# A change to a kernel

A Trainium2 kernel in raw Bass. Each change is traced through the code before it is run; then its result is given, and at the end why.

## The inputs

From the reference program:

~~~python
D_MODEL = 1024
BATCH = 1
SEQ = 1024
DEPTH = 1
ATTN_HEADS = 8
KV_HEADS = 2
HEAD_DIM = 64
ATTN_WIDTH = ATTN_HEADS * HEAD_DIM
KV_WIDTH = KV_HEADS * HEAD_DIM
CONV_CHANNELS = D_MODEL - ATTN_WIDTH
MIX_WIDTH = ATTN_WIDTH + CONV_CHANNELS
IN_WIDTH = ATTN_WIDTH + 2 * KV_WIDTH + 2 * CONV_CHANNELS
CONV_KERNEL = 31
WINDOW = 128
BLOCK = 128
ROPE_THETA = 10000.0
PEER_HEADS = 8
N_KEYS = 128
N_EXPERTS = N_KEYS * N_KEYS
PEER_QDIM = 256
PEER_TOPK = 16
PEER_BLOCK = 128
EPS = 1e-6
NEG = -1e30
kernel_name = "hymba_conformer_swa_peer_block"
_drawn_inputs = setup_inputs
def setup_inputs(seed: int = 0) -> dict:
    key = jax.random.key(seed)
    ks = jax.random.split(key, 20)
    f32 = jnp.float32
    L = DEPTH
    def gain(k, n):
        return (1.0 + 0.02 * jax.random.normal(k, (L, n), f32))
    return {
        "x": jax.random.normal(ks[0], (BATCH, SEQ, D_MODEL), f32),
        "norm_mix_g": gain(ks[1], D_MODEL),
        "w_in": jax.random.normal(ks[2], (L, D_MODEL, IN_WIDTH), f32) * D_MODEL ** -0.5,
        "conv_w": jax.random.normal(ks[3], (L, CONV_KERNEL, CONV_CHANNELS), f32) * CONV_KERNEL ** -0.5,
        "conv_b": 0.02 * jax.random.normal(ks[4], (L, CONV_CHANNELS), f32),
        "conv_ln_g": gain(ks[5], CONV_CHANNELS),
        "conv_ln_b": 0.02 * jax.random.normal(ks[6], (L, CONV_CHANNELS), f32),
        "attn_sinks": 0.5 * jax.random.normal(ks[7], (L, ATTN_HEADS), f32),
        "attn_out_g": gain(ks[8], ATTN_WIDTH),
        "conv_out_g": gain(ks[9], CONV_CHANNELS),
        "w_out": jax.random.normal(ks[10], (L, MIX_WIDTH, D_MODEL), f32) * (0.5 * MIX_WIDTH ** -0.5),
        "norm_ffn_g": gain(ks[11], D_MODEL),
        "peer_w_q": jax.random.normal(ks[12], (L, D_MODEL, PEER_HEADS * PEER_QDIM), f32) * D_MODEL ** -0.5,
        "peer_sub_keys": jax.random.normal(ks[13], (L, PEER_HEADS, 2, N_KEYS, PEER_QDIM // 2), f32) * (PEER_QDIM // 2) ** -0.5,
        "peer_u": jax.random.normal(ks[14], (L, N_EXPERTS, D_MODEL), f32) * D_MODEL ** -0.5,
        "peer_v": jax.random.normal(ks[15], (L, N_EXPERTS, D_MODEL), f32) * 0.5,
        "final_norm_g": (1.0 + 0.02 * jax.random.normal(ks[16], (D_MODEL,), f32)),
    }
def setup_inputs(seed=0):
    import zlib
    import numpy as np
    out = dict(_drawn_inputs(seed))
    spreads = {}
    factors = {'conv_ln_b': 2.792,
     'attn_sinks': 8.0,
     'attn_out_g': 2.986,
     'conv_out_g': 2.864,
     'final_norm_g': 2.86}
    for name, (base, spread) in spreads.items():
        noise = np.random.default_rng([zlib.crc32(name.encode()), seed]).standard_normal(out[name].shape)
        drawn = base * np.exp(spread * noise) if base else spread * noise
        out[name] = __import__('jax').numpy.asarray(drawn.astype(out[name].dtype))
    for name, factor in factors.items():
        out[name] = (out[name] * factor).astype(out[name].dtype)
    return out
~~~

## The kernel

This version passes the check below. Parts that the changes do not touch are left out, as marked.

~~~python
from contextlib import ExitStack
import concourse.bass as bass
from concourse import mybir
P = 128
D = 1024
T = 1024
DK = D // P
NT = T // P
HEADS, KVH, HD = 8, 2, 64
GQ = HEADS // KVH
CONV = 512
CC = CONV // P
TAPS = 31
# ... lines 14 to 17 left out
EPS = 1e-6
NEG = -1e30
LOWEST = -3.0e38
HALF = T // 2
HT = HALF // P
SUB = 32
HOT = 8
# ... lines 25 to 33 left out
PT = HT - 1
HSLOTS = 4
# ... lines 36 to 39 left out
NB = NKEY // 4
WIDTH = 4 * P
# ... lines 42 to 55 left out
VALUE_GROUPS = 28
TICKS = GC + 8
SHARES = (3, 3, 3, 3, 9, 2, 2, 2, 3, 3, 3, 3)
GROUP_SHARES = sum(SHARES)
AHEAD = 6
VS = 7
USLOTS = 3
# ... lines 63 to 76 stand in the diff
G_EPS = CW + CC * TAPS
G_PI = G_EPS + 1
G_END = G_PI + 1
F32 = mybir.dt.float32
F32R = mybir.dt.float32r
U32 = mybir.dt.uint32
# ... lines 83 to 85 left out
AX = mybir.AxisListType
# ... lines 87 to 109 left out
def decoder_block(nc, x, xT, w_in, w_out, w_q, keysT, uT, uX, u_tab, v_tab, ffn_g, consts, params, final_g, out):
    gates = nc.dram_tensor("gates", (NG, P, HALF // SUB, GC, SUB), F32, kind="Internal").ap()
    hidden = nc.dram_tensor("hidden", (PT * P, PITCH), F32, kind="Internal").ap()
# ... lines 113 to 118 left out
    early = ExitStack()
    def sb(name, shape, dt=F32, where=ctx):
        return where.enter_context(nc.sbuf_tensor(name, shape, dt))
    def at(offset, name, shape, dt=F32):
        with ExitStack() as there:
            if offset:
                there.enter_context(nc.sbuf_tensor(f"below_{name}", [P, offset // 4], F32))
            return there.enter_context(nc.sbuf_tensor(name, shape, dt))
    def sem(name):
        return ctx.enter_context(nc.semaphore(name))
    with ctx:
        con = sb("con", [P, C_COS])
        par = sb("par", [P, G_END])
        small = sb("small", [P, 64])
        iota2 = sb("iota2", [P, NKEY, 2], BF16)
        acc = sb("acc", [P, NT, D], where=early)
        ident = con[:, C_ID:C_ID + P]
        ones = con[:, C_ONE:C_ONE + P]
        iota = con[:, C_IOTA:C_IOTA + P]
        hnT = sb("hnT", [P, DK, T], where=early)
        rope = sb("rope", [P, 2, T], where=early)
        wide = sb("wide", [P, DK, T], where=early)
        wbuf = sb("wbuf", [P, 4, DK, P], where=early)
        ubuf = sb("ubuf", [P, CC, T + TAPS - 1], where=early)
        tmp = sb("tmp", [P, 2, T], where=early)
        tmp2 = sb("tmp2", [P, T], where=early)
        rb = sb("rb", [P, T], where=early)
# ... lines 146 to 152 stand in the diff
        early.close()
        o_all = acc[:, HT:NT, :].rearrange("p n (e d) -> p (n e) d", e=2)
        HN, MID = 32768, 65536
        wql = at(MID, "wql", [P, 2, DK, P], F32R)
        keys = at(MID + 8192, "keys", [P, HP, NKEY])
        qc = at(MID + 16384, "qc", [P, 2, T])
# ... lines 159 to 161 left out
        xh = [at(MID + 40960, "xh0", [P, DK, HALF], F32R), at(MID + 90592, "xh1", [P, DK, HALF], F32R)]
        xl = [at(MID + 57344, "xl0", [P, DK, HALF], F32R), at(MID + 106976, "xl1", [P, DK, HALF], F32R)]
# ... lines 164 to 208 left out
        ps = ctx.enter_context(nc.psum_tensor("ps", [P, 8, 512], F32))
        def candidate_sums(i):
            st = s16[:, i, :, :].rearrange("p (h s) k -> p h s k", s=2)
            return [(cand[:, :, a0 * TOPK:a0 * TOPK + na * nb].rearrange("p h (a b) -> p h a b", a=na),
                     st[:, :, 0, a0:a0 + na].unsqueeze(3).to_broadcast([P, PH, na, nb]),
                     st[:, :, 1, 0:nb].unsqueeze(2).to_broadcast([P, PH, na, nb]))
# ... lines 215 to 217 left out
        def bank2(b):
            return ps[:, b:b + 2, :].rearrange("p b n -> p (b n)")
        consts_in, rope_in, params_in = sem("consts_in"), sem("rope_in"), sem("params_in")
        xT_in = [sem(f"xT_in{k}") for k in range(DK)]
        x_in = [sem("x_in0"), sem("x_in1")]
        w_in_slot = [sem(f"w_in_slot{k}") for k in range(4)]
        wq_in_slot = [sem(f"wq_in_slot{k}") for k in range(2)]
# ... lines 225 to 234 stand in the diff
        ao_root, ao_rec, ao_scaled, ao_t, ao_mixed, at_ready, at_added = sems(
            "ao_root ao_rec ao_scaled ao_t ao_mixed at_ready at_added")
        wo_ready, h_ready, h_root, h_rec, h_scaled, h_t, hnT_ready = sems(
            "wo_ready h_ready h_root h_rec h_scaled h_t hnT_ready")
        q_ready, q_copied, ks_ready, ks_free, wqh_ready, wql_ready = sems("q_ready q_copied ks_ready ks_free wqh_ready wql_ready")
        xraw_in = [sem(f"xraw_in{r}") for r in range(QB)]
        hx_ready, lx_ready, x_used, h1_ready, h1_free = sems("hx_ready lx_ready x_used h1_ready h1_free")
        hst_out = [sem(f"hst_out{n}") for n in range(HSLOTS)]
        best_ready, exp_ready, sel_ready, selT_ps, selT_ready = sems("best_ready exp_ready sel_ready selT_ps selT_ready")
        ids_ready = sem("ids_ready")
        el_in = [sem(f"el_in{k}") for k in range(VALUES_IN)]
        xt_in, xt_ready, dot_read, dot_done, hlast_out = sems("xt_in xt_ready dot_read dot_done hlast_out")
        u_got = [sem(f"u_got{k}") for k in range(US)]
        act_ready, wA_ready = sems("act_ready wA_ready")
        x_out, x_back = sems("x_out x_back")
        rows_out, rows_in = sem("rows_out"), [sem("rows_in0"), sem("rows_in1")]
        v_got = [sem(f"v_got{k}") for k in range(VS)]
        cb_done, a_done = sems("cb_done a_done")
        hot_eq, hot_plain, hot_scaled, gp_ready, gp_free = sems("hot_eq hot_plain hot_scaled gp_ready gp_free")
        gates_out = [sem("gates_out0"), sem("gates_out1")]
        xh_ready, xl_ready = sem("xh_ready"), sem("xl_ready")
        u_in = [sem(f"u_in{k}") for k in range(2)]
        v_in = [sem(f"v_in{k}") for k in range(GC)]
        g_in = sem("g_in")
        uh_ready, ul_ready, vh_ready, vl_ready = sems("uh_ready ul_ready vh_ready vl_ready")
        hp_ready, gelu_ready, w_ready, wh_ready, wl_ready = sems("hp_ready gelu_ready w_ready wh_ready wl_ready")
        op_ready, op_free = sems("op_ready op_free")
        f_root, f_ready, fg_in = sems("f_root f_ready fg_in")
        f_out = sem("f_out")
# ... lines 264 to 286 stand in the diff
            def load_wq(m):
                if m >= 2:
                    sp.wait_ge(wql_ready, m - 1)
                sp.dma_start(wqbuf[:, m % 2, :, :], w_q[m]).then_inc(wq_in_slot[m % 2], 16)
            def load_x(Q):
                if Q >= QB:
# ... lines 293 to 299 left out
            def store_hidden(B):
                for n in range(PT):
                    e = B * PT + n
                    sp.wait_ge(h1_free, e + 1)
                    dst = hidden[n * P:(n + 1) * P, B * WIDTH:(B + 1) * WIDTH]
                    if B == NB - 1:
                        sp.dma_start(dst, hlast[:, n, :]).then_inc(hlast_out, 16)
                    else:
                        sp.dma_start(dst, hst[:, e % HSLOTS, :]).then_inc(hst_out[e % HSLOTS], 16)
# ... lines 309 to 318 left out
            sp.dma_start(h_rows[:, :, :], acc[:, :, :]).then_inc(rows_out, 16)
            for Q in range(QB, QB + 3):
                load_x(Q)
            for B in range(NB):
# ... lines 323 to 340 left out
                if B == hot_quarter(HT * BLOCKS - 1) // QB + 1:
                    for b in range(2):
                        sp.wait_ge(gates_out[b], 16 * (HALF // SUB // 2))
# ... lines 344 to 347 left out
            def load_rows(half):
                if half == 0:
                    sp.wait_ge(hlast_out, 16 * PT)
                sp.dma_start(acc[:, half * HT:(half + 1) * HT, :],
                             h_rows[:, half * HT:(half + 1) * HT, :]).then_inc(rows_in[half], 16)
# ... lines 353 to 375 left out
            for n in range(NT):
                sp.wait_ge(f_ready, n + 1)
                sp.dma_start(out[n * P:(n + 1) * P, :], acc[:, n, :]).then_inc(f_out, 16)
            sp.wait_ge(f_out, 16 * NT)
        @block.gpsimd
        def _(pool):
            nc.gpsimd.memset(ubuf[:, :, 0:TAPS - 1], 0.0)
# ... lines 383 to 391 stand in the diff
                                        par[:, B_CONV + c:B_CONV + c + 1], ALU.mult, ALU.add)
                for k in range(1, TAPS):
                    nc.gpsimd.tensor_scalar(tap[:, k % 2, :], ubuf[:, c, k:k + T],
                                            par[:, CW + c * TAPS + k:CW + c * TAPS + k + 1], 0.0, ALU.mult, ALU.add)
                    pool.drain()
                    nc.gpsimd.tensor_tensor(y, y, tap[:, k % 2, :], ALU.add)
                pool.drain()
                pool.sem_inc(conv_pool, 1)
            for m in range(HP):
                pool.wait_ge(wqh_ready, m + 1)
                nc.gpsimd.tensor_tensor(wql[:, m % 2, :, :], wqbuf[:, m % 2, :, :], wqh[:, m % 2, :, :].bitcast(F32),
                                        ALU.subtract).then_inc(wql_ready, 1)
            def scale_hot(n):
# ... lines 405 to 408 left out
                nc.gpsimd.tensor_tensor(hot[:, b % ROWS, 1, :, :].rearrange("p (c e) k -> p c e k", e=2),
                                        marks[:, b % RAW, 1, :, :, :].rearrange("p c k e -> p c e k"),
                                        gate.unsqueeze(3).to_broadcast([P, HOT // 2, 2, NKEY]),
                                        ALU.mult).then_inc(hot_scaled, 1)
            def gather_value(q):
# ... lines 414 to 421 left out
                nc.gpsimd.indirect_dma_start(
                    out=hsel[:, n, k:k + 1], out_offset=None, in_=hidden_items,
                    in_offset=bass.IndirectOffsetOnAxis(ap=idsE[:, n, k:k + 1], axis=0)).then_inc(el_in[c % VALUES_IN], 16)
            def gather_dot(k):
# ... lines 426 to 432 left out
                nc.gpsimd.indirect_dma_start(
                    out=uring[k % US][:, :], out_offset=None, in_=u_rows,
                    in_offset=bass.IndirectOffsetOnAxis(ap=idsA[:, 0, k:k + 1], axis=0)).then_inc(u_got[k % US], 16)
            def gather_row(q):
# ... lines 437 to 443 left out
                nc.gpsimd.indirect_dma_start(
                    out=vring[q % VS][:, :], out_offset=None, in_=v_rows,
                    in_offset=bass.IndirectOffsetOnAxis(ap=idsA[:, n, k:k + 1], axis=0)).then_inc(v_got[q % VS], 16)
            pool.sem_inc(hot_scaled, RAW)
# ... lines 448 to 462 left out
            for step in range(NG * TICKS):
# ... lines 464 to 467 left out
                while rows < rows_end or values < values_end:
                    if rows < rows_end:
                        gather_row(rows)
                        rows += 1
                    if values < values_end:
                        gather_value(values)
# ... lines 474 to 520 stand in the diff
                act.drain()
            for s in range(NS + 1):
                if s < NS:
                    probs(s)
                if s:
                    act.wait_ge(pt_ready, s)
# ... lines 527 to 534 stand in the diff
            out_squares(NT - 1)
            nc.scalar.activation(small[:, 8:16], small[:, 0:8], ACT.Sqrt, bias=par[:, G_EPS:G_PI],
                                 scale=1.0 / 512).then_inc(ao_root, 1)
            def scale_out(n):
                nc.scalar.mul(o_all[:, n, :], o_all[:, n, :], small[:, 16 + n:17 + n]).then_inc(ao_scaled, 1)
            act.wait_ge(ao_rec, 1)
# ... lines 541 to 543 left out
            nc.scalar.mul(rb[:, :], bank2(0), 1.0 / CONV).then_inc(ln_stat, 1)
            for n in range(4, NT):
                scale_out(n)
            def squares(c, k, waits):
# ... lines 548 to 550 left out
                nc.scalar.activation(tmp[:, k % 2, :], hnT[:, 4 + c, :], ACT.Square).then_inc(ln_sq, 1)
            for c in range(CC):
                squares(c, c, c + 1)
            act.wait_ge(ln_used, CC)
            nc.scalar.activation(rb[:, :], bank2(0), ACT.Sqrt, bias=par[:, G_EPS:G_PI], scale=1.0 / CONV).then_inc(ln_stat, 1)
            for c in range(CC):
                act.wait_ge(ln_y, CC + c + 1)
# ... lines 558 to 560 left out
                if CC + c >= 2:
                    act.wait_ge(ln_used, CC + c - 1)
                nc.scalar.activation(tmp[:, c % 2, :], y, ACT.Square).then_inc(ln_sq, 1)
            act.wait_ge(ln_used, 2 * CC)
            nc.scalar.activation(rb[:, :], bank2(0), ACT.Sqrt, bias=par[:, G_EPS:G_PI], scale=1.0 / CONV).then_inc(ln_stat, 1)
            def root(n):
# ... lines 567 to 569 left out
                nc.scalar.activation(small[:, 32 + n:33 + n], small[:, 24 + n:25 + n], ACT.Sqrt,
                                     bias=par[:, G_EPS:G_PI], scale=1.0 / D).then_inc(h_root, 1)
# ... lines 572 to 617 left out
            def evict(B, n):
# ... lines 619 to 622 left out
                dst = hlast[:, n, :] if B == NB - 1 else hst[:, e % HSLOTS, :]
# ... lines 624 to 632 left out
            def gather(n):
# ... lines 634 to 637 left out
                for e in range(HQ):
                    t0 = b * HOT % SUB + e * 4
# ... lines 640 to 698 left out
            def group(g, first=False, last=False):
                for c in range(GC):
# ... lines 701 to 708 left out
                    nc.scalar.copy(vh[:, c, :], v_raw[:, c % VR, :]).then_inc(vh_ready, 1)
# ... lines 710 to 712 left out
                    nc.scalar.activation(hg[:, c % 2, :], ps[:, c % 2, :], ACT.Gelu).then_inc(gelu_ready, 1)
                    act.wait_ge(w_ready, n + 1)
                    nc.scalar.copy(wh[:, c, :], hg[:, c % 2, :]).then_inc(wh_ready, 1)
# ... lines 716 to 721 left out
            def final_root(n0, n1):
                nc.scalar.activation(small[:, 8 + n0:8 + n1], small[:, n0:n1], ACT.Sqrt, bias=par[:, G_EPS:G_PI],
                                     scale=1.0 / D).then_inc(f_root, 1)
# ... lines 725 to 730 left out
            for n in range(HT):
                final_squares(n)
            final_root(0, HT)
            for t in range(HT):
                act.wait_ge(op_free, (NG - 1) * 8 + HT + t + 1)
                final_squares(HT + t)
# ... lines 737 to 784 stand in the diff
                mask = con[:, C_MASK0:C_MASK0 + 2 * P] if n == 0 else con[:, C_MASK:C_MASK + 2 * P]
                sink = par[:, SINK + g * GQ:SINK + (g + 1) * GQ]
                dve.wait_ge(sc_ready, s + 1)
# ... lines 788 to 808 stand in the diff
                    o_all[:, n, g * 256:(g + 1) * 256].rearrange("p (j d) -> p j d", j=GQ),
                    ps[:, out_bank(s), 0:256].rearrange("p (j d) -> p j d", j=GQ),
                    att[:, b, 5, :].unsqueeze(2).to_broadcast([P, GQ, HD]), ALU.mult).then_inc(o_done, 1)
            for s in range(NS + 2):
                if s < NS:
# ... lines 814 to 827 stand in the diff
                    hnT[:, 0:4, n * P:(n + 1) * P], ps[:, 2 + n % 2, :].rearrange("p (m t) -> p m t", m=4),
                    par[:, G_ATT:G_ATT + 4].unsqueeze(2).to_broadcast([P, 4, P]), ALU.mult).then_inc(ao_mixed, 1)
            def add_attention(n):
                dve.wait_ge(x_in[n // HT], 16)
                dve.wait_ge(at_ready, n + 1)
                nc.vector.tensor_tensor(acc[:, n, :], acc[:, n, :], bank2(4 + 2 * (n % 2)), ALU.add).then_inc(at_added, 1)
            dve.wait_ge(ao_root, 1)
            nc.vector.reciprocal(small[:, 16:24], small[:, 8:16]).then_inc(ao_rec, 1)
            dve.wait_ge(ln_stat, 1)
            for c in range(CC):
                y = hnT[:, 4 + c, :]
                nc.vector.tensor_tensor(y, y, rb[:, :], ALU.subtract).then_inc(ln_y, 1)
# ... lines 840 to 844 left out
            for c in range(CC):
                y = hnT[:, 4 + c, :]
                nc.vector.tensor_tensor(y, y, rb[:, :], ALU.mult).then_inc(ln_y, 1)
# ... lines 848 to 852 left out
            for c in range(CC):
                y = hnT[:, 4 + c, :]
                nc.vector.scalar_tensor_tensor(out=y, in0=y, scalar=par[:, G_CONV + c:G_CONV + c + 1], in1=rb[:, :],
                                               op0=ALU.mult, op1=ALU.mult).then_inc(ln_y, 1)
            for n in range(3, NT):
                add_attention(n)
            def normed(n):
                dve.wait_ge(h_t, n + 1)
                nc.vector.tensor_tensor(
                    hnT[:, :, n * P:(n + 1) * P], bank2(4 + 2 * (n % 2)).rearrange("p (m t) -> p m t", m=DK),
                    par[:, G_FFN:G_FFN + DK].unsqueeze(2).to_broadcast([P, DK, P]), ALU.mult).then_inc(hnT_ready, 1)
            def low_x(half, k):
                dve.wait_ge(xh_ready, half * DK + k + 1)
# ... lines 866 to 1052 left out
            def dot(k):
                dve.wait_ge(u_got[k % US], 16 * (k // US + 1))
                row = uring[k % US][:, :]
                nc.vector.scalar_tensor_tensor(out=row, in0=row, scalar=1.0, in1=bank2(6), op0=ALU.mult, op1=ALU.mult,
                                               accum_out=hsel[:, 0, k:k + 1]).then_inc(dot_read, 1)
# ... lines 1058 to 1083 left out
            def group(g, last=False):
# ... lines 1085 to 1087 left out
                for c in range(GC):
# ... lines 1089 to 1092 left out
                    nc.vector.tensor_tensor(vl[:, c, :], v_raw[:, c % VR, :], vh[:, c, :].bitcast(F32),
                                            ALU.subtract).then_inc(vl_ready, 1)
# ... lines 1095 to 1097 left out
                    nc.vector.tensor_tensor(hg[:, c % 2, :].rearrange("p (s t) -> p s t", t=SUB),
                                            hg[:, c % 2, :].rearrange("p (s t) -> p s t", t=SUB),
                                            gt[:, :, c, :], ALU.mult).then_inc(w_ready, 1)
                    rows(c)
                    dve.wait_ge(wh_ready, m + 1)
                    nc.vector.tensor_tensor(wl[:, c, :], hg[:, c % 2, :], wh[:, c, :].bitcast(F32),
                                            ALU.subtract).then_inc(wl_ready, 1)
                for k in range(8):
# ... lines 1106 to 1109 left out
                    dst = acc[:, HT + k % HT, (k // HT) * 512:(k // HT + 1) * 512]
                    nc.vector.tensor_tensor(dst, dst, ps[:, 2 + k % 4, :], ALU.add).then_inc(op_free, 1)
# ... lines 1112 to 1114 left out
            def final_tiles(n0, n1, roots):
                dve.wait_ge(f_root, roots)
                nc.vector.reciprocal(small[:, 16 + n0:16 + n1], small[:, 8 + n0:8 + n1])
                dve.drain()
                for n in range(n0, n1):
                    nc.vector.scalar_tensor_tensor(out=acc[:, n, :], in0=acc[:, n, :], scalar=small[:, 16 + n:17 + n],
                                                   in1=fg[:, :], op0=ALU.mult, op1=ALU.mult).then_inc(f_ready, 1)
# ... lines 1122 to 1124 left out
                final_tiles(n, n + 1, n - HT + 2)
        @block.tensor
        def _(pe):
            mm = nc.tensor.matmul
            pe.wait_ge(consts_in, 16)
            def sum_rows(bank, src, k, n):
# ... lines 1131 to 1187 stand in the diff
                pe.wait_ge(p_ready, s + 1)
                if s:
                    pe.wait_ge(pt_copied, s)
                for j in range(2 * GQ):
                    last = nc.tensor.transpose(ps[:, 4 + j // 4, (j % 4) * P:(j % 4 + 1) * P],
                                               sm[:, s % 3, j // 2, (j % 2) * P:(j % 2 + 1) * P], ident)
                last.then_inc(pt_ready, 1)
# ... lines 1195 to 1234 stand in the diff
            def turn_out(n):
                pe.wait_ge(ao_scaled, n + 1)
                if n >= 2:
                    pe.wait_ge(ao_mixed, n - 1)
                for m in range(4):
                    last = nc.tensor.transpose(ps[:, 2 + n % 2, m * P:(m + 1) * P], o_all[:, n, m * P:(m + 1) * P], ident)
                last.then_inc(ao_t, 1)
            def mix(n, bank, m0, ready):
                for hb in range(2):
                    for m in range(m0, m0 + 4):
                        last = mm(ps[:, bank + hb, :], hnT[:, m, n * P:(n + 1) * P],
                                  wide[:, m, hb * 512:(hb + 1) * 512], start=m == m0, stop=m == m0 + 3)
# ... lines 1247 to 1252 left out
            def sum_squares(r):
                for c in range(CC):
                    pe.wait_ge(ln_sq, r * CC + c + 1)
                    sum_rows(0, tmp[:, c % 2, :], c, CC).then_inc(ln_used, 1)
# ... lines 1257 to 1286 left out
            def key_scores(m):
                for half in range(2):
# ... lines 1289 to 1291 left out
                    for n in range(HT):
                        t0 = half * HALF + n * P
# ... lines 1294 to 1333 left out
            def hidden_quarter(Q):
                B, quarter = divmod(Q, QB)
                pe.wait_ge(lx_ready, Q + 1)
                for n in range(PT):
                    e, t0 = B * PT + n, (n + 1) * P
# ... lines 1339 to 1399 left out
def constants():
# ... lines 1401 to 1405 left out
    half = HD // 2
# ... lines 1407 to 1413 left out
    inv = (10000.0 ** (-np.arange(half) / half)).astype(np.float32)
    ang = np.arange(T, dtype=np.float32)[None, :] * inv[:, None]
    con[:, C_COS:C_COS + T] = np.tile(np.cos(ang.astype(np.float64)), (P // half, 1))
    con[:, C_SIN:C_SIN + T] = np.tile(np.sin(ang.astype(np.float64)), (P // half, 1))
    return con
def kernel(**inputs):
    import numpy as np
    import concourse.bacc as bacc
    from concourse.bass_utils import run_bass_kernel_spmd
    a = {k: np.asarray(inputs[k]) for k in _INS}
    def rows(m):
        return m.reshape(m.shape[0] // P, P, -1).transpose(1, 0, 2)
    def cols(v):
        return v.reshape(-1, P).T
    x = a["x"].reshape(T, D)
# ... lines 1429 to 1435 stand in the diff
    uT = a["peer_u"][0].reshape(NKEY, P, DK, P).transpose(0, 3, 2, 1).reshape(NKEY, P, D)
    uX = a["peer_u"][0].reshape(NB, WIDTH, DK, P).transpose(0, 3, 2, 1)
    u_tab = a["peer_u"][0].reshape(NKEY, P, D)
    v_tab = a["peer_v"][0].reshape(NKEY, P, D)
    conv_w = a["conv_w"][0].T.reshape(CC, P, TAPS).transpose(1, 0, 2).reshape(P, CC * TAPS)
    params = np.concatenate(
        [cols(a["norm_mix_g"][0]), cols(a["norm_ffn_g"][0]), cols(a["attn_out_g"][0]), cols(a["conv_out_g"][0]),
         cols(a["conv_b"][0]), cols(a["conv_ln_g"][0]), cols(a["conv_ln_b"][0]),
         np.tile(a["attn_sinks"][0][None, :], (P, 1)), conv_w, np.full((P, 1), EPS, np.float32),
         PITCH * np.arange(P, dtype=np.float32)[:, None]], axis=1)
    data = {"x": x, "xT": rows(np.ascontiguousarray(x.T)), "w_in": w_blocks, "w_out": rows(a["w_out"][0]), "w_q": w_q,
# ... lines 1447 to 1458 left out
~~~

## The check

Each version is built for the chip and then run in the instruction-level simulator with its race detector on. The run must end, and the outputs must be finite and agree with the reference within bounds. A version can fail by a data race, a semaphore race, a deadlock, NaN or inf, wrong values, a read of memory that it has not written, or a refusal by the build. The simulator fills memory that was never written with NaN and refuses most reads of bytes that still belong to an earlier tile. The race detector takes semaphore waits and drains, with what follows from them, as order. Queue order serves between TensorE's matmuls and transposes, except in the row-tile case below; on another engine it does not order a compute instruction's write after an earlier compute instruction's read, whatever the distance. It also counts as data races, when nothing orders them, two engines on one PSUM bank and 32-partition quadrant, reads included; two matmuls from different row tiles of one tiling mode into one bank and quadrant; and two Pool instructions in which different Q7 cores both read or both write the same 16 partitions, the cores being counted from each operand's start partition. A wait on an engine's compute instruction covers its earlier compute instructions. Most reads of SBUF or PSUM bytes last written under another tensor's name are refused, padding included.

## Change 1, to the kernel above

~~~diff
--- before.py
+++ after.py
@@ -63,14 +63,13 @@
 VR = 2
 PER_GROUP = P // (NG // HT)
 DOT_CHUNKS = P // PER_GROUP
-CH_GATE = (0, 2, 10, 12)
-CH_K, CH_V, CH_Q = 4, 5, 6
+CH_GATE = (0, 2, 7, 5)
+CH_K, CH_Q, CH_V = 4, 9, 13
 NCH = 14
-NCH_ALONE = 12
-LAST_C = CC - 1
-CONV_STEP = 9
-CONV_TAPS = 5
-TAPS_BETWEEN = (12, 8, 4, 4, 2)
+GATE_BLOCKS = (0, 1, 2, 3, 5, 6, 7, 8)
+DVE_CHUNKS = (1, 3, 2)
+def pair_of(blk):
+    return 2 * blk if blk < 3 else 2 * ((blk - 3) % 2)
 C_ID, C_ONE, C_IOTA, C_ROT, C_MASK0, C_MASK, C_COS, C_SIN = 0, 128, 256, 384, 512, 768, 1024, 2048
 C_END = 3072
 G_MIX, G_FFN, G_ATT, G_CONV, B_CONV, LN_G, LN_B, SINK, CW = 0, 8, 16, 20, 24, 28, 32, 36, 44
@@ -146,7 +145,7 @@
         qT = sb("qT", [P, GQ, T], where=early)
         kT = sb("kT", [P, P + T], where=early)
         vv = sb("vv", [P, NT + 1, P], where=early)
-        sm = sb("sm", [P, 3, GQ, 2 * P], where=early)
+        sm = sb("sm", [P, 3, GQ, 2 * P + 4], where=early)
         pT = sb("pT", [P, 2 * GQ, P], where=early)
         att = sb("att", [P, 4, 6, GQ], where=early)
         tap = sb("tap", [P, 2, T], where=early)
@@ -225,10 +224,12 @@
         wout_in, keys_in = sem("wout_in"), sem("keys_in")
         def sems(names):
             return [sem(n) for n in names.split()]
-        pads_ready, sq_ready, sq_used, rms_root, hn_ready = sems("pads_ready sq_ready sq_used rms_root hn_ready")
-        proj_ready = sem("proj_ready")
-        raw_ready, rot_ready, rope_done, v_copied = sems("raw_ready rot_ready rope_done v_copied")
-        gate_out, conv_dve, conv_pool, part_ready, part_out = sems("gate_out conv_dve conv_pool part_ready part_out")
+        pads_ready, xg_ready, sq_upper, rms_root = sems("pads_ready xg_ready sq_upper rms_root")
+        diag_ready, rb_ps, rb_ready = sems("diag_ready rb_ps rb_ready")
+        proj_ready, gate_taken = sems("proj_ready gate_taken")
+        raw_ready, cos_done, rot_ready, rope_done, v_copied = sems("raw_ready cos_done rot_ready rope_done v_copied")
+        gate_out, conv_dve, conv_pool = sems("gate_out conv_dve conv_pool")
+        x_early = sem("x_early")
         ln_sum, ln_stat, ln_y, ln_sq, ln_used = sems("ln_sum ln_stat ln_y ln_sq ln_used")
         sc_ready, sm_ready, sc_free, p_ready, pt_ready, pt_copied, o_ready, o_done = sems(
             "sc_ready sm_ready sc_free p_ready pt_ready pt_copied o_ready o_done")
@@ -264,23 +265,25 @@
         block = ctx.enter_context(nc.Block())
         STEPS = [(n, g) for n in range(NT) for g in range(KVH)]
         NS = len(STEPS)
-        PART_STEPS = 9
         def out_bank(s):
-            return 7 if s >= PART_STEPS and s % 2 else 6
+            return 6 + s % 2
         @block.sync
         def _(sp):
             sp.dma_start(con[:, :], consts[:, 0:C_COS]).then_inc(consts_in, 16)
             sp.dma_start(par[:, :], params).then_inc(params_in, 16)
+            sp.dma_start(wbuf[:, 0, :, :], w_in[0]).then_inc(w_in_slot[0], 16)
             for k in range(DK):
                 sp.dma_start(wide[:, k, :], xT[:, k, :]).then_inc(xT_in[k], 16)
-            for c in range(4):
+            sp.dma_start(wbuf[:, 1, :, :], w_in[1]).then_inc(w_in_slot[1], 16)
+            sp.dma_start(acc[:, 0:HT, :], x[0:HALF, :].rearrange("(n p) d -> p n d", p=P)).then_inc(x_in[0], 16)
+            sp.dma_start(acc[:, HT:NT, :], x[HALF:T, :].rearrange("(n p) d -> p n d", p=P)).then_inc(x_early, 16)
+            for c in range(2, 4):
                 sp.dma_start(wbuf[:, c, :, :], w_in[c]).then_inc(w_in_slot[c], 16)
             sp.dma_start(rope[:, :, :], consts[:, C_COS:C_END].rearrange("p (s t) -> p s t", s=2)).then_inc(rope_in, 16)
             for c in range(4, NCH):
                 sp.wait_ge(proj_ready, c - 3)
                 sp.dma_start(wbuf[:, c % 4, :, :], w_in[c]).then_inc(w_in_slot[c % 4], 16)
-            sp.dma_start(acc[:, 0:HT, :], x[0:HALF, :].rearrange("(n p) d -> p n d", p=P)).then_inc(x_in[0], 16)
-            sp.wait_ge(part_ready, 4)
+            sp.wait_ge(proj_ready, NCH)
             sp.dma_start(wide[:, :, :], w_out).then_inc(wout_in, 16)
             sp.wait_ge(ao_t, NT)
             sp.dma_start(acc[:, HT:NT, :], x[HALF:T, :].rearrange("(n p) d -> p n d", p=P)).then_inc(x_in[1], 16)
@@ -383,9 +386,9 @@
             nc.gpsimd.memset(kT[:, 0:P], 0.0)
             nc.gpsimd.memset(vv[:, 0, :], 0.0).then_inc(pads_ready, 1)
             pool.wait_ge(pads_ready, 1)
-            for c in (0, 2):
+            for c in (0,):
                 u, y = ubuf[:, c, TAPS - 1:], hnT[:, 4 + c, :]
-                pool.wait_ge(gate_out, 2 * c + 2)
+                pool.wait_ge(gate_out, 1)
                 nc.gpsimd.tensor_tensor(u, u, y, ALU.mult)
                 pool.drain()
                 nc.gpsimd.tensor_scalar(y, ubuf[:, c, 0:T], par[:, CW + c * TAPS:CW + c * TAPS + 1],
@@ -474,47 +477,46 @@
                         values += 1
         @block.scalar
         def _(act):
+            act.wait_ge(params_in, 16)
             for k in range(DK):
                 act.wait_ge(xT_in[k], 16)
-                if k >= 2:
-                    act.wait_ge(sq_used, k - 1)
-                nc.scalar.activation(tmp[:, k % 2, :], wide[:, k, :], ACT.Square).then_inc(sq_ready, 1)
-            act.wait_ge(sq_used, DK)
-            act.wait_ge(params_in, 16)
-            nc.scalar.activation(rb[:, :], bank2(0), ACT.Sqrt, bias=par[:, G_EPS:G_PI], scale=1.0 / D).then_inc(rms_root, 1)
+                nc.scalar.mul(wide[:, k, :], wide[:, k, :], par[:, G_MIX + k:G_MIX + k + 1]).then_inc(xg_ready, 1)
+            act.wait_ge(x_in[0], 16)
+            for n in range(HT):
+                nc.scalar.activation(tmp[:, 0, :], acc[:, n, :], ACT.Square, accum_out=small[:, 48 + n:49 + n])
+                act.drain()
+            act.wait_ge(sq_upper, 1)
+            nc.scalar.activation(small[:, 56:64], small[:, 48:56], ACT.Sqrt, bias=par[:, G_EPS:G_PI],
+                                 scale=1.0 / D).then_inc(rms_root, 1)
+            act.wait_ge(rb_ps, 1)
+            nc.scalar.copy(rb[:, :], bank2(6)).then_inc(rb_ready, 1)
             def copy_raw(r, blk):
                 act.wait_ge(proj_ready, blk + 1)
                 if r >= 2:
-                    act.wait_ge(rope_done, r - 1)
-                nc.scalar.copy(tmp[:, r % 2, :], bank2(2 * (blk % 2))).then_inc(raw_ready, 1)
-            def gated(c):
-                act.wait_ge(proj_ready, CH_GATE[c] + 1)
-                nc.scalar.copy(ubuf[:, c, TAPS - 1:], bank2(0)).then_inc(gate_out, 1)
-                act.wait_ge(proj_ready, CH_GATE[c] + 2)
-                nc.scalar.activation(hnT[:, 4 + c, :], bank2(2), ACT.Sigmoid).then_inc(gate_out, 1)
-            gated(0)
-            gated(1)
+                    act.wait_ge(rot_ready, r - 1)
+                nc.scalar.copy(tmp[:, r % 2, :], bank2(pair_of(blk))).then_inc(raw_ready, 1)
+            def gated(c, taken):
+                act.wait_ge(gate_taken, taken)
+                y = hnT[:, 4 + c, :]
+                nc.scalar.activation(y, y, ACT.Sigmoid).then_inc(gate_out, 1)
+            gated(0, 2)
+            gated(1, 4)
             copy_raw(0, CH_K)
-            act.wait_ge(proj_ready, CH_V + 1)
-            nc.scalar.copy(vv[:, 1:NT + 1, :].rearrange("p n d -> p (n d)"), bank2(2 * (CH_V % 2))).then_inc(v_copied, 1)
+            gated(3, 6)
+            gated(2, 8)
             for j in range(GQ):
                 copy_raw(1 + j, CH_Q + j)
-            gated(2)
-            def copy_part(j):
-                act.wait_ge(part_ready, j + 1)
-                t0 = j % 2 * HALF
-                dst = ubuf[:, LAST_C, TAPS - 1 + t0:TAPS - 1 + t0 + HALF] if j < 2 else hnT[:, 4 + LAST_C, t0:t0 + HALF]
-                nc.scalar.copy(dst, ps[:, 7, :]).then_inc(part_out, 1)
-                if j == 3:
-                    act.drain()
-                    y = hnT[:, 4 + LAST_C, :]
-                    nc.scalar.activation(y, y, ACT.Sigmoid).then_inc(gate_out, 2)
+            act.wait_ge(proj_ready, CH_V + 1)
+            for n in range(NT):
+                last = nc.scalar.mul(vv[:, 1 + n, :], ps[:, pair_of(CH_V) + n // 4, (n % 4) * P:(n % 4 + 1) * P],
+                                     small[:, 56 + n:57 + n])
+            last.then_inc(v_copied, 1)
             def probs(s):
                 act.wait_ge(sm_ready, s + 1)
                 for j in range(GQ):
-                    nc.scalar.activation(sm[:, s % 3, j, :], sm[:, s % 3, j, :], ACT.Exp, bias=att[:, s % 4, 1, j:j + 1],
-                                         accum_out=att[:, s % 4, 3, j:j + 1])
-                nc.scalar.activation(att[:, s % 4, 4, :], att[:, s % 4, 2, :], ACT.Exp).then_inc(p_ready, 1)
+                    last = nc.scalar.activation(sm[:, s % 3, j, 0:2 * P + 1], sm[:, s % 3, j, 0:2 * P + 1], ACT.Exp,
+                                                bias=att[:, s % 4, 1, j:j + 1], accum_out=att[:, s % 4, 3, j:j + 1])
+                last.then_inc(p_ready, 1)
             def out_squares(n):
                 act.wait_ge(o_done, 2 * n + 2)
                 nc.scalar.activation(tmp2[:, 0:512], o_all[:, n, :], ACT.Square, accum_out=small[:, n:n + 1])
@@ -527,8 +529,6 @@
                     if s >= 2:
                         act.wait_ge(o_ready, s - 1)
                     nc.scalar.copy(pT[:, :, :].rearrange("p j q -> p (j q)"), bank2(4)).then_inc(pt_copied, 1)
-                if s % 2 == 0 and 2 <= s <= 8:
-                    copy_part(s // 2 - 1)
                 if s % 2 and s >= 5:
                     out_squares((s - 5) // 2)
             out_squares(NT - 2)
@@ -737,48 +737,82 @@
                 final_root(HT + t, HT + t + 1)
         @block.vector
         def _(dve):
+            dve.wait_ge(x_early, 16)
+            for n in range(HT, NT):
+                nc.vector.scalar_tensor_tensor(out=tmp2[:, :], in0=acc[:, n, :], scalar=1.0, in1=acc[:, n, :],
+                                               op0=ALU.mult, op1=ALU.mult, accum_out=small[:, 48 + n:49 + n])
+                dve.drain()
+            dve.sem_inc(sq_upper, 1)
             dve.wait_ge(rms_root, 1)
-            nc.vector.reciprocal(rb[:, :], rb[:, :])
+            nc.vector.reciprocal(small[:, 56:64], small[:, 56:64])
             dve.drain()
-            for k in range(DK):
-                nc.vector.scalar_tensor_tensor(out=wide[:, k, :], in0=wide[:, k, :], scalar=par[:, G_MIX + k:G_MIX + k + 1],
-                                               in1=rb[:, :], op0=ALU.mult, op1=ALU.mult).then_inc(hn_ready, 1)
+            nc.vector.tensor_tensor(tmp[:, 1, :].rearrange("p (n k) -> p n k", n=NT),
+                                    ident.unsqueeze(1).to_broadcast([P, NT, P]),
+                                    small[:, 56:64].unsqueeze(2).to_broadcast([P, NT, P]), ALU.mult).then_inc(diag_ready, 1)
             dve.wait_ge(pads_ready, 1)
+            def scaled_gate(c, half):
+                blk = CH_GATE[c] + half
+                dst = hnT[:, 4 + c, :] if half else ubuf[:, c, TAPS - 1:]
+                dve.wait_ge(proj_ready, blk + 1)
+                nc.vector.tensor_tensor(dst, bank2(pair_of(blk)), rb[:, :], ALU.mult).then_inc(gate_taken, 1)
             def gate_values(c):
                 u = ubuf[:, c, TAPS - 1:]
-                dve.wait_ge(gate_out, 2 * c + 2)
+                dve.wait_ge(gate_out, (0, 1, 3, 2).index(c) + 1)
                 nc.vector.tensor_tensor(u, u, hnT[:, 4 + c, :], ALU.mult)
-            def first_tap(c):
+            def taps(c, k0, k1):
+                for k in range(k0, k1):
+                    w = par[:, CW + c * TAPS + k:CW + c * TAPS + k + 1]
+                    dve.drain()
+                    if k == 0:
+                        nc.vector.tensor_scalar(bank2(6), ubuf[:, c, 0:T], w, par[:, B_CONV + c:B_CONV + c + 1],
+                                                ALU.mult, ALU.add)
+                    elif k < TAPS - 1:
+                        nc.vector.scalar_tensor_tensor(out=bank2(6), in0=ubuf[:, c, k:k + T], scalar=w, in1=bank2(6),
+                                                       op0=ALU.mult, op1=ALU.add)
+                    else:
+                        nc.vector.scalar_tensor_tensor(out=hnT[:, 4 + c, :], in0=ubuf[:, c, k:k + T], scalar=w, in1=bank2(6),
+                                                       op0=ALU.mult, op1=ALU.add).then_inc(conv_dve, 1)
+            def turn_cos(r):
+                dst = kT[:, P:P + T] if r == 0 else qT[:, r - 1, :]
+                blk = CH_Q + r - 1 if r else CH_K
+                dve.wait_ge(proj_ready, blk + 1)
+                nc.vector.tensor_tensor(dst, bank2(pair_of(blk)), rope[:, 0, :], ALU.mult).then_inc(cos_done, 1)
+            def turn_sin(r):
+                dst = kT[:, P:P + T] if r == 0 else qT[:, r - 1, :]
+                dve.wait_ge(rot_ready, r + 1)
+                nc.vector.tensor_tensor(bank2(4), bank2(4), rope[:, 1, :], ALU.mult)
                 dve.drain()
-                nc.vector.tensor_scalar(hnT[:, 4 + c, :], ubuf[:, c, 0:T], par[:, CW + c * TAPS:CW + c * TAPS + 1],
-                                        par[:, B_CONV + c:B_CONV + c + 1], ALU.mult, ALU.add)
-            def add_tap(c, k):
-                y = hnT[:, 4 + c, :]
-                dve.drain()
-                nc.vector.scalar_tensor_tensor(out=y, in0=ubuf[:, c, bass.ds(k, T)],
-                                               scalar=par[:, bass.ds(k + CW + c * TAPS, 1)], in1=y,
-                                               op0=ALU.mult, op1=ALU.add)
+                nc.vector.tensor_tensor(dst, dst, bank2(4), ALU.add).then_inc(rope_done, 1)
+            dve.wait_ge(rb_ready, 1)
+            scaled_gate(0, 0)
+            scaled_gate(0, 1)
+            dve.wait_ge(rope_in, 16)
+            for r in range(2):
+                nc.vector.tensor_tensor(rope[:, r, :], rope[:, r, :], rb[:, :], ALU.mult)
+            scaled_gate(1, 0)
+            scaled_gate(1, 1)
             gate_values(1)
-            first_tap(1)
-            def turned(r):
-                dst = kT[:, P:P + T] if r == 0 else qT[:, r - 1, :]
-                dve.wait_ge(raw_ready, r + 1)
-                nc.vector.tensor_tensor(dst, tmp[:, r % 2, :], rope[:, 0, :], ALU.mult)
-                dve.wait_ge(rot_ready, r + 1)
-                nc.vector.tensor_tensor(tmp2[:, :], bank2(4), rope[:, 1, :], ALU.mult)
-                dve.drain()
-                nc.vector.tensor_tensor(dst, dst, tmp2[:, :], ALU.add).then_inc(rope_done, 1)
-            taps = 1
-            for r, count in enumerate(TAPS_BETWEEN):
-                for k in range(taps, taps + count):
-                    add_tap(1, k)
-                taps += count
-                if r == len(TAPS_BETWEEN) - 1:
-                    dve.drain()
-                    dve.sem_inc(conv_dve, 1)
-                if r == 0:
-                    dve.wait_ge(rope_in, 16)
-                turned(r)
+            taps(1, 0, 10)
+            turn_cos(0)
+            taps(1, 10, 20)
+            scaled_gate(3, 0)
+            turn_sin(0)
+            taps(1, 20, TAPS)
+            scaled_gate(3, 1)
+            gate_values(3)
+            taps(3, 0, 6)
+            scaled_gate(2, 0)
+            taps(3, 6, 18)
+            scaled_gate(2, 1)
+            taps(3, 18, TAPS)
+            gate_values(2)
+            taps(2, 0, 1)
+            for j in range(GQ - 1):
+                turn_cos(1 + j)
+                taps(2, 1 + 10 * j, 11 + 10 * j)
+                turn_sin(1 + j)
+            turn_cos(GQ)
+            turn_sin(GQ)
             def soft(s):
                 n, g = STEPS[s]
                 b, m = s % 4, s % 3
@@ -788,21 +822,17 @@
                 if s >= 3:
                     dve.wait_ge(pt_ready, s - 2)
                 nc.vector.scalar_tensor_tensor(
-                    out=sm[:, m, :, :], in0=bank2(2 * (s % 2)).rearrange("p (j k) -> p j k", j=GQ), scalar=float(HD) ** -0.5,
+                    out=sm[:, m, :, 0:2 * P], in0=bank2(2 * (s % 2)).rearrange("p (j k) -> p j k", j=GQ), scalar=float(HD) ** -0.5,
                     in1=mask.unsqueeze(1).to_broadcast([P, GQ, 2 * P]), op0=ALU.mult, op1=ALU.add).then_inc(sc_free, 1)
+                nc.vector.tensor_copy(sm[:, m, :, 2 * P:2 * P + 1], sink.unsqueeze(2))
                 dve.drain()
-                nc.vector.tensor_reduce(att[:, b, 0, :], sm[:, m, :, :], AX.X, ALU.max)
+                nc.vector.tensor_reduce(att[:, b, 0, :], sm[:, m, :, 0:2 * P + 1], AX.X, ALU.max)
                 dve.drain()
-                nc.vector.tensor_tensor(att[:, b, 0, :], att[:, b, 0, :], sink, ALU.max)
-                dve.drain()
-                nc.vector.tensor_scalar(att[:, b, 1, :], att[:, b, 0, :], -1.0, None, ALU.mult)
-                nc.vector.tensor_tensor(att[:, b, 2, :], sink, att[:, b, 0, :], ALU.subtract).then_inc(sm_ready, 1)
+                nc.vector.tensor_scalar(att[:, b, 1, :], att[:, b, 0, :], -1.0, None, ALU.mult).then_inc(sm_ready, 1)
             def weighted(s):
                 n, g = STEPS[s]
                 b = s % 4
                 dve.wait_ge(o_ready, s + 1)
-                nc.vector.tensor_tensor(att[:, b, 3, :], att[:, b, 3, :], att[:, b, 4, :], ALU.add)
-                dve.drain()
                 nc.vector.reciprocal(att[:, b, 5, :], att[:, b, 3, :])
                 dve.drain()
                 nc.vector.tensor_tensor(
@@ -814,14 +844,6 @@
                     soft(s)
                 if s >= 2:
                     weighted(s - 2)
-                if s == CONV_STEP:
-                    gate_values(LAST_C)
-                    first_tap(LAST_C)
-                elif s > CONV_STEP:
-                    for k in range(1 + (s - CONV_STEP - 1) * CONV_TAPS, min(TAPS, 1 + (s - CONV_STEP) * CONV_TAPS)):
-                        add_tap(LAST_C, k)
-            dve.drain()
-            dve.sem_inc(conv_dve, 1)
             def mixed_out(n):
                 dve.wait_ge(ao_t, n + 1)
                 nc.vector.tensor_tensor(
@@ -1131,57 +1153,68 @@
                 for hb in range(2):
                     last = mm(ps[:, bank + hb, :], ones, src[:, hb * 512:(hb + 1) * 512], start=k == 0, stop=k == n - 1)
                 return last
-            for k in range(DK):
-                pe.wait_ge(sq_ready, k + 1)
-                sum_rows(0, tmp[:, k % 2, :], k, DK).then_inc(sq_used, 1)
             def rotate(r):
                 pe.wait_ge(raw_ready, r + 1)
                 if r:
                     pe.wait_ge(rope_done, r)
+                else:
+                    pe.wait_ge(gate_taken, 3)
                 for hb in range(2):
                     last = mm(ps[:, 4 + hb, :], con[:, C_ROT:C_ROT + P], tmp[:, r % 2, hb * 512:(hb + 1) * 512],
                               start=True, stop=True)
                 last.then_inc(rot_ready, 1)
-            pe.wait_ge(rms_root, 1)
-            for blk in range(NCH_ALONE):
+            def taken(blk):
+                if blk in GATE_BLOCKS:
+                    pe.wait_ge(gate_taken, GATE_BLOCKS.index(blk) + 1)
+                elif blk == CH_K:
+                    pe.wait_ge(raw_ready, 1)
+                    pe.wait_ge(cos_done, 1)
+                else:
+                    pe.wait_ge(raw_ready, blk - CH_Q + 2)
+                    pe.wait_ge(cos_done, blk - CH_Q + 2)
+            for blk in range(NCH):
                 pe.wait_ge(w_in_slot[blk % 4], 16 * (blk // 4 + 1))
-                back = blk - 2
-                if 0 <= back < CH_K:
-                    pe.wait_ge(gate_out, back + 1)
-                elif back == CH_K:
-                    pe.wait_ge(raw_ready, 1)
-                elif back == CH_V:
-                    pe.wait_ge(v_copied, 1)
-                elif back >= CH_Q:
-                    pe.wait_ge(raw_ready, back - CH_Q + 2)
-                w = wbuf[:, blk % 4, :, :]
+                if blk == 2:
+                    pe.wait_ge(diag_ready, 1)
+                    for n in range(NT):
+                        last = mm(ps[:, 6 + n // 4, (n % 4) * P:(n % 4 + 1) * P], ones, tmp[:, 1, n * P:(n + 1) * P],
+                                  start=True, stop=True)
+                    last.then_inc(rb_ps, 1)
+                if blk in (3, 4):
+                    taken(blk - 3)
+                elif blk >= 5:
+                    taken(blk - 2)
+                w, bank = wbuf[:, blk % 4, :, :], pair_of(blk)
                 if blk == CH_V:
                     for n in range(NT):
                         for k in range(DK):
-                            last = mm(ps[:, 2 + n // 4, (n % 4) * P:(n % 4 + 1) * P], wide[:, k, n * P:(n + 1) * P],
+                            last = mm(ps[:, bank + n // 4, (n % 4) * P:(n % 4 + 1) * P], wide[:, k, n * P:(n + 1) * P],
                                       w[:, k, :], start=k == 0, stop=k == DK - 1)
+                        if n == 3:
+                            rotate(GQ)
                 else:
                     for k in range(DK):
                         if blk == 0:
-                            pe.wait_ge(hn_ready, k + 1)
+                            pe.wait_ge(xg_ready, k + 1)
                         for hb in range(2):
-                            last = mm(ps[:, 2 * (blk % 2) + hb, :], w[:, k, :], wide[:, k, hb * 512:(hb + 1) * 512],
+                            last = mm(ps[:, bank + hb, :], w[:, k, :], wide[:, k, hb * 512:(hb + 1) * 512],
                                       start=k == 0, stop=k == DK - 1)
                 last.then_inc(proj_ready, 1)
-                if blk == CH_V:
+                if blk == CH_K + 1:
                     rotate(0)
-                if CH_Q < blk <= CH_Q + GQ:
+                if CH_Q < blk < CH_V:
                     rotate(blk - CH_Q)
             def scores(s):
                 n, g = STEPS[s]
                 if s >= 2:
                     pe.wait_ge(sc_free, s - 1)
+                elif s == 0:
+                    pe.wait_ge(v_copied, 1)
                 for j in range(GQ):
                     last = mm(ps[:, 2 * (s % 2) + j // 2, (j % 2) * 256:(j % 2 + 1) * 256],
                               qT[g * HD:(g + 1) * HD, j, n * P:(n + 1) * P], kT[g * HD:(g + 1) * HD, n * P:n * P + 2 * P],
                               start=True, stop=True)
                 last.then_inc(sc_ready, 1)
-            pe.wait_ge(gate_out, 6)
             pe.wait_ge(rope_done, 1 + GQ)
             pe.wait_ge(pads_ready, 1)
             def turn_probs(s):
@@ -1195,40 +1228,24 @@
             def weigh(s):
                 n, g = STEPS[s]
                 pe.wait_ge(pt_copied, s + 1)
-                if s == PART_STEPS:
-                    pe.wait_ge(part_out, 4)
-                elif s > PART_STEPS:
+                if s == 0:
+                    pe.wait_ge(conv_dve, len(DVE_CHUNKS))
+                elif s >= 2:
                     pe.wait_ge(o_done, s - 1)
-                elif s:
-                    pe.wait_ge(o_done, s)
                 for j in range(GQ):
                     for kb in range(2):
                         last = mm(ps[:, out_bank(s), j * HD:(j + 1) * HD], pT[:, 2 * j + kb, :],
                                   vv[:, n + kb, g * HD:(g + 1) * HD], start=kb == 0, stop=kb == 1)
                 last.then_inc(o_ready, 1)
-            def project_part(j, part):
-                blk = NCH_ALONE + j // 2
-                if part == 0:
-                    pe.wait_ge(w_in_slot[blk % 4], 16 * (blk // 4 + 1))
-                    if j:
-                        pe.wait_ge(part_out, j)
-                for k in range(part * DK // 2, (part + 1) * DK // 2):
-                    last = mm(ps[:, 7, :], wbuf[:, blk % 4, k, :], wide[:, k, j % 2 * HALF:(j % 2 + 1) * HALF],
-                              start=k == 0, stop=k == DK - 1)
-                if part:
-                    last.then_inc(part_ready, 1)
             scores(0)
             scores(1)
             for s in range(NS):
                 turn_probs(s)
                 if s + 2 < NS:
                     scores(s + 2)
-                if s < 8:
-                    project_part(s // 2, s % 2)
                 weigh(s)
             pe.wait_ge(sc_free, NS)
-            pe.wait_ge(conv_dve, CC - 2)
-            pe.wait_ge(conv_pool, 2)
+            pe.wait_ge(conv_pool, 1)
             for c in range(CC):
                 last = sum_rows(0, hnT[:, 4 + c, :], c, CC)
             last.then_inc(ln_sum, 1)
@@ -1429,7 +1446,7 @@
     w_in = a["w_in"][0]
     q_cols = np.arange(HEADS * HD).reshape(KVH, GQ, HD).transpose(1, 0, 2).reshape(GQ, P)
     gated = [np.arange(g + c * P, g + (c + 1) * P) for c in range(CC) for g in (768, 1280)]
-    blocks = gated[0:4] + [np.arange(512, 640), np.arange(640, 768), *q_cols] + gated[4:]
+    blocks = gated[0:4] + [np.arange(512, 640)] + gated[6:8] + gated[4:6] + [*q_cols, np.arange(640, 768)]
     w_blocks = np.stack([rows(w_in[:, b]) for b in blocks])
     w_q = np.stack([rows(b) for b in np.split(a["peer_w_q"][0], HP, axis=1)])
     keysT = a["peer_sub_keys"][0].reshape(HP, NKEY, P).transpose(2, 0, 1)
~~~

### Trace

1. Hunks in order.
 - Constants: K stays block 4, Q becomes blocks 9..12, V block 13. Gate chunks sit at (0, 2, 7, 5), and `pair_of` maps blocks to PSUM pairs.
 - `sm` rows grow by 4 floats.
 - Semaphores are renamed; `xg_ready`, `sq_upper`, `diag_ready`, `rb_ps`, `rb_ready`, `gate_taken`, `cos_done` and `x_early` are new.
 - `out_bank` is 6 + s%2.
 - SP loads both halves of x early.
 - Pool convolves chunk 0 only.
 - ACT: scales `wide` by the gain, squares rows of `acc`, copies `rb`, applies sigmoid in place, makes raw copies, scales V, and runs exp over 257 columns.
 - DVE: squares the upper half, builds a diagonal, takes gates, accumulates taps in banks 6-7, and runs `turn_cos`/`turn_sin`.
 - `soft`/`weighted` carry the sink as an extra column.
 - PE: new block order and waits; project_part is removed.
 - Host: `blocks` is reordered.

2. Space. Bytes per partition: con 4096, par 680, small 256, iota2 512, acc 32768, hnT 32768, rope 8192, wide 32768, wbuf 16384, ubuf 16864, tmp 8192, tmp2 4096, rb 4096, qT 16384, kT 4608, vv 4608, sm 12480, pT 4096, att 384, tap 8192. The sum is 212424. The Trainium skill's SBUF page gives about 208 KiB usable, which is 212992. It fits with a few hundred bytes left, apart from small alignment gaps.

3. Weight order. `gated[0:4]` gives blocks 0..3 (chunks 0 and 1) and K is 4. `gated[6:8]` is chunk 3 at 5 and 6, and `gated[4:6]` is chunk 2 at 7 and 8. Q and V follow. This matches `CH_GATE = (0, 2, 7, 5)`.

4. Norm factor. ACT squares `acc[:, n]` for n 0..3 after `x_in[0]`, DVE squares n 4..7 after `x_early`, and `sq_upper` is incremented after a drain. The root goes to `small[:, 56:64]`, DVE inverts it and drains, and the diagonal fills `tmp[:, 1, :]`. `ones` times the diagonal puts r_t on every partition in banks 6-7, and ACT copies it to `rb`. Does each consumer apply r_t once? Gates multiply by `rb`. Q and K get it through `rope` scaled by `rb`, on both cos and sin. V gets it from `small[:, 56 + n:57 + n]`, whose partition is the token within tile n. The values are right. ACT's read of `small` follows DVE's reciprocal through diag_ready and rb_ps.

5. PE block loop, first trips. Blocks 0, 1, 2 use banks 0-1, 2-3, 4-5. The `rb` matmuls before block 2 use 6-7. Block 3 (banks 0-1) waits `taken(0)`, which is gate_taken 1. Block 4 (banks 2-3) waits gate_taken 2. Block 5 (banks 0-1) waits gate_taken 4. Then `rotate(0)` writes banks 4-5 after gate_taken 3, so block 2 has been read. Block 6 (banks 2-3) waits raw_ready 1 and cos_done 1.

6. Middle and last trips, with the question whether any wait is circular. Block 8 needs gate_taken 6, which DVE gives after `turn_sin(0)`; that needs rot_ready 1, already issued after block 5. Block 10 needs gate_taken 8, then `rotate(1)` needs raw_ready 2 and rope_done 1. Block 11 needs raw_ready 2 and cos_done 2. Block 12 needs raw_ready 3, whose copy waits only rot_ready 1. Block 13 needs raw_ready 4 and cos_done 4. `rotate(4)` inside it needs raw_ready 5, whose copy waits rot_ready 3, and rope_done 4. No cycle appears.

7. Who reads each projection? Gate blocks are read by DVE only, V by ACT only. K and Q are read by two engines. ACT runs `act.wait_ge(proj_ready, blk + 1)` and `nc.scalar.copy(tmp[:, r % 2, :], bank2(pair_of(blk)))`. DVE runs `dve.wait_ge(proj_ready, blk + 1)` and `nc.vector.tensor_tensor(dst, bank2(pair_of(blk)), rope[:, 0, :], ALU.mult)`. Is there anything between them?

8. Take K, r = 0: block 4, banks 2-3. ACT goes `gated(1, 4)`, then `copy_raw(0, CH_K)`, whose only own wait is proj_ready 5. DVE goes `gate_values(1)`, which waits gate_out 2 (ACT's `gated(1, 4)`, ahead of the copy), then ten taps and `turn_cos(0)`, waiting proj_ready 5. No DVE wait there covers raw_ready, and ACT does not wait on cos_done. Only PE waits on both, before block 6. The ten taps delay DVE in time but give no order.

9. Take Q, r = 1: block 9, banks 0-1. ACT follows `gated(2, 8)` and then waits proj_ready 10. DVE's `gate_values(2)` waits gate_out 4, which again ends before the copy, and `taps(2, 0, 1)` leads to `turn_cos(1)` with proj_ready 10. Both engines may start on the same increment. The Trainium skill's PSUM page says that ScalarE reading with VectorE reading one bank and quadrant raises a collision and returns wrong data; the stated check counts reads too. Nothing closes this one.

10. Banks 6-7. DVE's first tap writes them after `dve.wait_ge(rb_ready, 1)`, so ACT's copy is finished. Each tap follows a drain. `weigh(0)` waits `conv_dve` 3, and chunks 1, 3 and 2 each give one. Ordered.

11. Banks 4-5. `turn_sin` multiplies in place and adds with one PSUM input, a legal form in fp32. `rotate(r)` waits rope_done r. The first `turn_probs` follows rope_done 5. `scores(0)` waits v_copied, which also covers ACT's earlier raw copies.

12. `tmp` reuse. `copy_raw(r)` with r >= 2 waits rot_ready r-1, so the rotation of r-2 has read the slot. DVE no longer reads it. The diagonal in slot 1 was read before rb_ps, which ACT awaited.

13. Softmax. Column 256 takes the sink, then drain, max over 257, negate, exp with `accum_out` over 257. The denominator includes exp(sink - max). Columns 257..259 are never read. Transposes take only columns below 256.

14. Pool and output. Chunk 0 waits gate_out 1, and conv_pool reaches 1 as PE expects. `o_all` overwrites the upper `acc` after its squares have drained, and x is reloaded after ao_t.

15. Weighing. The values, the counts and the waits for progress hold. What remains is the pair of ACT and DVE reads of one PSUM pair with only the shared `proj_ready` before them, first at K on banks 2-3 and again at Q. That absence holds on every schedule in a detector that takes only waits and drains as order. The forecast is a data race by PSUM bank conflict.

Verdict before the run: it fails with a data race (chance of passing: 6 in 100).

### Result

The version failed with a data race.

~~~text
PsumBankConflict: PSUM bank conflict (core 0): DVE READ(ps) and the earlier Activation READ(ps) both use PSUM bank 2, partitions 0-31, and nothing orders them: the earlier instruction is Activation instruction #17 and engine DVE is only synchronized with Activation instructions through #16.
Prior Instruction I-5901 : ACT TensorCopy wait:S[proj_ready]>=5 out=[dt.float32@tmp_set:[[2048, 128], [1, 1024]]] in=[dt.float32@ps_set+1024:[[4096, 128], [1, 1024]]]  update:S[raw_ready]++1
Current Instruction I-8974 : DVE TensorTensor wait:S[proj_ready]>=5 out=[dt.float32@kT_set+128:[[1152, 128], [1, 1024]]] in=[dt.float32@ps_set+1024:[[4096, 128], [1, 1024]], dt.float32@rope_set:[[2048, 128], [1, 1024]]] op=AluOpType.mult  update:S[cos_done]++1
~~~

## Trying a fix

Steps 7 and 8 found this. ACT instruction #17 is `copy_raw(0, CH_K)`; the DVE instruction is the multiply in `turn_cos(0)`. Both wait `proj_ready` 5, and DVE knows ACT only through #16. `turn_cos` must wait for `raw_ready` r + 1; that one line also cures every Q block.

~~~diff
--- before.py
+++ after.py
@@ -776,5 +776,5 @@
                 dst = kT[:, P:P + T] if r == 0 else qT[:, r - 1, :]
                 blk = CH_Q + r - 1 if r else CH_K
-                dve.wait_ge(proj_ready, blk + 1)
+                dve.wait_ge(raw_ready, r + 1)
                 nc.vector.tensor_tensor(dst, bank2(pair_of(blk)), rope[:, 0, :], ALU.mult).then_inc(cos_done, 1)
             def turn_sin(r):
~~~

`raw_ready` r + 1 follows ACT's read, which itself waited for `proj_ready` of that block, so the matmuls stay ordered too. No cycle arises: `copy_raw(r)` needs at most `rot_ready` r - 1 and `gate_taken` 8, both supplied before `turn_cos(r)` needs them. PE still frees each pair on both counts. A remaining risk is DVE's read of `ident` without its own `consts_in` wait, though the run passed that point. Chance of passing: 86 in 100.

The patched version passed the check.

The pass confirms the order for K and all four Q blocks; no chip ran it. The patch cures the fault and gives up only the overlap of the two reads. The forecast's "needs at most `rot_ready` r - 1 and `gate_taken` 8" is false: `copy_raw` also waits `proj_ready` blk + 1. "PE still frees each pair on both counts" fails for block 12, which has no `taken` call; `v_copied` and `rope_done` 5 cover it.

## Why change 1 failed

The stated check and the Trainium skill's PSUM page decide it: two engines may not access one bank and 32-partition quadrant unordered, reads included. Before the change ACT alone read the projection banks, and DVE waited on `raw_ready` and read `tmp`.

On a chip, overlapping reads raise `PSUM_COLLISION` and mostly return wrong data, by that page. Whether the ten taps keep the K reads apart in time was not run.

The trace in hindsight. The verdict and the kind of failure were right. Step 8 decided it. Step 9's further case at Q was real by the same lines and is removed by the same repair, though the message names only K.

Step 6 is false in "whose copy waits only rot_ready 1": `copy_raw(2, 10)` waits `proj_ready` 11 as well. The conclusion of no cycle stands, because block 10 precedes block 12 on PE.

The byte sum of 212424 recounts correctly. The pass of the patched version, which shares all other lines, settles the doubts on space, progress, tap banks and softmax for the check.

To carry over. When a second engine is moved from an SBUF copy to reading the PSUM bank directly, check that the two readers are ordered with each other wherever they touch one bank and 32-partition quadrant. A shared wait on the producer, or the producer's waits on both, does not do that.
